# A change to a kernel

A Trainium2 kernel in raw Bass. Each change is traced through the code before it is run; then its result is given, and at the end why.

## The inputs

From the reference program:

~~~python
D_MODEL = 1024
BATCH = 1
SEQ = 256
DEPTH = 1
N_HEADS_A = 8
N_KV_HEADS_A = 2
HEAD_DIM_A = 64
IDX_HEADS = 8
IDX_DIM = 64
TOPK_MAX = 256
Q_BLOCK = 128
CONV_CH = 512
CONV_WIDTH = 31
N_MEM = 256
MEM_HEADS = 4
MEM_HEAD_DIM = 128
N_BRANCHES = 3
N_GROUPS = 4
EXPERTS_PER_GROUP = 8
N_EXPERTS = N_GROUPS * EXPERTS_PER_GROUP
TOP_K_INNER = 2
D_FF_EXPERT = 256
ROPE_THETA = 10000.0
EPS = 1e-6
SPLIT_SIZES = (
    N_HEADS_A * HEAD_DIM_A,
    N_KV_HEADS_A * HEAD_DIM_A,
    N_KV_HEADS_A * HEAD_DIM_A,
    IDX_HEADS * IDX_DIM,
    IDX_DIM,
    IDX_HEADS,
    2 * CONV_CH,
    MEM_HEADS * MEM_HEAD_DIM,
    N_BRANCHES * D_MODEL,
)
IN_COLS = sum(SPLIT_SIZES)
DEPTH_2 = 2
HEAD_DIM = 64
MIX_WIDTH = D_MODEL
ATT_Q_HEADS = (MIX_WIDTH // 2) // HEAD_DIM
ATT_KV_HEADS = 2
ATT_GROUP = ATT_Q_HEADS // ATT_KV_HEADS
ATT_WIDTH = ATT_Q_HEADS * HEAD_DIM
ATT_KV_WIDTH = ATT_KV_HEADS * HEAD_DIM
WINDOW = 128
BLOCK = 128
RWKV_HEADS = (MIX_WIDTH // 4) // HEAD_DIM
N_MOD = 9
def setup_inputs(seed=0):
    out = dict(first_inputs(seed))
    for name, value in second_inputs(seed + 1).items():
        if name != "x":
            out[name + "_2"] = value
    return out
def setup_inputs(seed=0):
    import zlib
    import numpy as np
    out = dict(_drawn_inputs(seed))
    spreads = {}
    factors = {'b_gate': 8.0,
     'ln_b': 4.933,
     'g_mem': 3.443,
     'g_qm': 8.0,
     'g_km': 3.572,
     'b_re': 8.0,
     'att_q_gain_2': 7.604,
     'att_k_gain_2': 7.569,
     'att_sinks_2': 12.271,
     'rwkv_w_w2_2': 8.0,
     'rwkv_a0_2': 3.63,
     'rwkv_a_w2_2': 4.054,
     'rwkv_k_k_2': 2.67,
     'rwkv_gn_w_2': 3.482,
     'rwkv_gn_b_2': 21.868}
    for name, (base, spread) in spreads.items():
        noise = np.random.default_rng([zlib.crc32(name.encode()), seed]).standard_normal(out[name].shape)
        drawn = base * np.exp(spread * noise) if base else spread * noise
        out[name] = __import__('jax').numpy.asarray(drawn.astype(out[name].dtype))
    for name, factor in factors.items():
        out[name] = (out[name] * factor).astype(out[name].dtype)
    return out
~~~

## The kernel

This version passes the check below. Parts that the changes do not touch are left out, as marked.

~~~python
import math
from contextlib import ExitStack
from dataclasses import dataclass
import numpy as np
import concourse.bass as bass
from concourse import mybir
P = 128
D = 1024
KD = D // P
T = 256
NT = T // P
EPS = 1e-6
# ... lines 13 to 24 left out
CHUNK = 64
# ... lines 26 to 32 left out
def _constants():
# ... lines 34 to 53 left out
    row, tok = p[:, None] % CHUNK, np.arange(CHUNK)[None, :]
    strict, incl = (row < tok).astype(np.float32), (row <= tok).astype(np.float32)
    eyes = (row == tok).astype(np.float32)
    levels = []
    for m in (1, 2, 4, 8, 16, 32):
        blk = row // (2 * m) == tok // (2 * m)
        levels.append((blk & (row % (2 * m) < m) & (tok % (2 * m) >= m)).astype(np.float32))
    reset = np.tile((np.arange(T) % CHUNK != 0).astype(np.float32), (P, 1))
# ... lines 62 to 65 left out
    parts = dict(ones=ones, small=small, eye=eye, half=half, rot=rot, dup0=dup0, dup1=dup1, cos=cos,
                 sin=sin, causal0=causal0, causal1=causal1, window1=window1, strict=strict, incl=incl, eyes=eyes,
                 reset=reset, before=(p[:, None] < p[None, :]).astype(np.float32),
                 iota=np.tile(p.astype(np.float32), (P, 1)), **{f"level{n}": v for n, v in enumerate(levels)})
    at, where = 0, {}
# ... lines 71 to 84 left out
SEMAPHORES = {
    "const_in": "constants", **{f"x_in{n}": "two chunks of the tokens' features" for n in range(KD // 2)},
    "mem_in": "the memory's features", "first_in": "the first norms' gains",
    "zeros": "zeros for products that nobody reads",
    "vectors_in": "the other small inputs", "const_more": "the other constants",
    **{f"slab{s}_in": "a weight slab in this slot" for s in range(SLOTS)},
    **{f"ada_in{r}": "a piece of w_ada in this place" for r in range(4)}, "out_written": "the result is in DRAM",
    "d_in0": "the down weights of an even unit", "d_in1": "those of an odd one",
    "for_act": "a product for ScalarE", "for_dve": "a product for VectorE", "for_gather": "a chunk of gathered h",
    "read_by_act": "ScalarE has read one and written what came of it",
    "read_by_dve": "VectorE has read one and written what came of it",
    "up_done": "gate|up of a step", "half_mid": "a unit's first four chunks of up weights are used",
    "tr_done": "a step's activations, turned", "down_done": "a unit's part of the output",
    "bank_done": "one of the first three banks of a part's output is complete",
    "scattered": "a group's output is added to its tokens", "c_in": "c in every partition",
    "y_done": "the recurrence's output is complete",
    "act_step": "a step of its own chain", "c_act": "silu(c) in every partition",
    "mem_sq": "squares of the memory", "mem_sum": "their sum over the chunks",
    "sq": "two chunks of squares, or one of the last two of a norm", "sq_pair": "the sum of two chunks of squares", "rs": "reciprocal norms", "ki_sq": "squares of the index key",
    "qka_sq": "squares of attention queries and key", "qkm_sq": "squares of memory queries and keys",
    "rl_ready": "rectified index logits", "glu_in": "conv value and gate", "att_exp": "exponentials and sums",
    "att_pT": "transposed probabilities", "oa_ready": "sparse attention output", "om_ready": "memory attention output",
    "swa_ready": "window attention output", "ob_ready": "conv branch output", "ob_gate": "its sigmoid", "memh_used": "memory keys and values are projected", "router_exp": "the router's exponentials",
    "silu_ready": "silu of a gate block", "praw_ready": "RWKV projections", "lora_in": "low-rank inputs",
    "sw_ready": "decay and rate sigmoids", "kk_sq": "squares of the removal key", "att_sq": "squares of q and k",
    "w_ready": "decay products", "sconv_in": "short conv inputs", "m1_ready": "first half of a doubling",
    "r_ready": "a chunk's right-hand side", "yc_sq": "squares of the centred output",
    "kdup_ready": "keys on both partition halves",
    "uhi_ready": "the high part of half of a unit's up weights", "dhi_ready": "that of its down weights",
    "gt_hi": "a step's turned activations, high part (or whole, for a gathered tile)",
    "hg_high": "the high part of a chunk of the gathered h", "y_copied": "half of a group's output, on chip",
    "tok_ready": "h by tokens",
    "h_high": "the high part of a chunk of the normalised residual",
    "in_high": "the high part of the first norm's output, then of a chunk of the gated sum",
    "ulo_ready": "the low part of half of a unit's up weights", "dlo_ready": "that of its down weights",
    "gt_lo": "a step's turned activations, low part", "hg_low": "a chunk of the gathered h, low part",
    "h_split": "both parts of a chunk of the normalised residual",
    "in_split": "both parts of the first norm's output, then of a chunk of the gated sum",
    "dve_step": "a step of its own chains", "hn": "a chunk of the normalised residual",
    "memh": "a chunk of the normalised memory", "memh_all": "all of it, its source is free",
    "rs_used": "the reciprocal norms are used", "ki_normed": "index key, normed", "idx_roped": "index queries and key",
    "qka_normed": "queries and key, normed", "rl_used": "rectified logits are used", "qa_roped": "queries, rotated",
    "ka_roped": "key, rotated", "dsa_mask": "the mask of selected keys", "qkm_normed": "memory queries and keys, normed",
    "conv_y": "convolution output", "att_max": "scaled scores and their maxima", "att_p": "probabilities",
    "yc_ready": "centred output", "yn_ready": "scaled output", "merged": "gated sum of the branches",
    "x_ready": "a chunk of the residual", "router_max": "the groups' maximum",
    "router_top2": "the two best experts' logits", "goh_ready": "each token's group, one-hot",
    "ids_ready": "the groups in the order of work", "perm_ready": "the gathering matrices",
    "cin_ready": "combine weights within a token's group", "cg_ready": "those of the gathered tokens",
    "phi_ready": "the high part of a slab of a split projection", "plo_ready": "and its low part",
    "gut": "a step's hidden activations", "ada_step": "128 sums of adaLN, a column",
    "state_ready": "the recurrent state",
    "pm_ready": "token-shifted projections", "kk_raw": "removal key before its norm", "cs_ready": "summed log decays",
    "kk_sum": "its clamped squared norm", "bonus_in": "r k r_k", "rwkv_in": "the recurrence's operands",
# ... lines 139 to 145 stand in the diff
GATHER_PLACES = 3
GATES_PLAIN = 2
VALUES = P + 8
FIRST = P + 8
SCORES_AT = {2: (0, 1), 3: (2, 3), 4: (4, 5), 5: (6, 7)}
GATE_SLABS, OUT_SLABS, MIX_SLABS = (24 - GATES_PLAIN) // 2, 4, 6
STAGE1_SLABS = GATE_SLABS + OUT_SLABS
@dataclass
class Unit:
    kind: str
    group: int
    x: int
    seg: int
    u: int
    steps: list
    halves: list
def plan():
# ... lines 163 to 166 left out
    for seg, members in enumerate(kinds):
        here, s0 = [], s
        for n, (kind, group, x) in enumerate(members):
# ... lines 170 to 197 left out
COUPLED = {1: ("BT", "kap", "al", "strict"), 2: ("C1T", "be", "rho", "incl"), 3: ("C2T", "kap", "rho", "incl")}
class Seen:
    def __init__(self):
        self.n, self.i, self.per, self.at = {}, None, {}, {}
# ... lines 202 to 207 left out
        self.i, self.per, self.at = i, per, dict(self.n)
# ... lines 209 to 215 left out
def build(nc, a, out, dbg=None):
    F = mybir.dt.float32
# ... lines 218 to 223 left out
    with ctx:
        def sb(name, shape):
            return ctx.enter_context(nc.sbuf_tensor(name, shape, F))
        S = {name: ctx.enter_context(nc.semaphore(name)) for name in SEMAPHORES}
# ... lines 228 to 231 left out
        at, part = 0, {}
        for name, n in VECTORS:
            part[name] = vectors[:, at:at + n]
            at += n
        par0, par1, par2, taps, b_ada, bbc = (part[n] for n in ("par0", "par1", "par2", "taps", "b_ada", "bbc"))
        router = part["router"].rearrange("p (k c) -> p k c", k=KD)
        lora_wa, lora_g = (part[n].rearrange("p (l t) -> p l t", l=LAYERS) for n in ("lora_wa", "lora_g"))
# ... lines 239 to 256 left out
        bank = [ctx.enter_context(nc.psum_tensor(f"bank{i}", [P, 512], F)) for i in range(8)]
# ... lines 258 to 305 left out
        permT = [rsB[:, 0:T], rsB[:, T:2 * T], part["router"][:, 0:T]]
# ... lines 307 to 317 left out
        B2 = layout(0, q=(4, T), k=(T,), kdup=(2, T), v=(NT, P), praw=(8, 1 + T),
                    pm=(8, T), W=(2, T), gB=(2, T), sw=(2, T), csp=(2, T), Winv=(2, T), Wprev=(2, T), aa=(2, T),
                    kk=(2, T), al=(2, T), be=(2, T), kap=(2, T), rho=(2, T), bon=(2, T),
                    ysh=(8, T), AT=(2, 512), BT=(2, 512), Tm=(2, 512), TT=(2, 512), off=(2, 512),
                    M1=(2, 512), R=(T,), state=(2, P), cb=(2, T), cc=(2, T), ch=(2, T), cu=(2, 2 + T),
# ... lines 323 to 325 left out
        for n, name in enumerate(("vt", "bt", "kt", "negU")):
# ... lines 327 to 330 left out
        CB = 4 * CHUNK
        HALVES = (slice(0, CHUNK), slice(CHUNK, P))
# ... lines 333 to 336 left out
        def blocks(v):
            return v.rearrange("p (a b) -> p a b", b=CHUNK)
        decays = B2["sw"].offset - region[:, 0:1].offset
        for n, name in enumerate(("sc", "pr")):
# ... lines 341 to 398 left out
        def place(s):
            return bank[s % (2 if unit_of(s).seg == 0 else 4)]
# ... lines 401 to 408 left out
        GROUPS = [(t, h) for t in range(NT) for h in (0, 1, 4, 5)]
# ... lines 410 to 416 left out
        def _(pe):
            w = Seen()
            n_slab = [0]
            def mm(o, lhsT, rhs, start=False):
                return nc.tensor.matmul(o, lhsT, rhs, start=start, stop=True, skip_group_check=True)
            def product(consumer):
# ... lines 423 to 431 left out
                return bank[b]
# ... lines 433 to 437 left out
            def ring_free(b):
                who, k = next((r for n, r in reversed(list(enumerate(ring))) if n % RING == b), (None, 0))
# ... lines 440 to 478 left out
            def projection_split(w_hi, x_hi, x_lo):
                here = {}
                def block(b):
# ... lines 482 to 484 left out
                    cols = slice((b % 2) * P, (b % 2 + 1) * P)
# ... lines 486 to 494 left out
            def project_split(blocks, w_hi, x_hi, x_lo, paced=None, high=None, consumer="act"):
                for b in blocks:
                    if b % 2 == 0:
                        hi, lo = split_slab(b // 2, w_hi)
                    if paced and b == 0:
                        places = [product(consumer)[:, 0:T] for _ in range(2)]
                        for kc in range(KD):
                            pe.wait_ge(S[high], w(high))
                            for x, ps in enumerate(places):
                                cols = slice(x * P, (x + 1) * P)
# ... lines 505 to 507 left out
                            for x, ps in enumerate(places):
# ... lines 509 to 514 left out
                    cols = slice((b % 2) * P, (b % 2 + 1) * P)
# ... lines 516 to 548 left out
            def attention(groups, q, kdup, v, pr, pT, mem=False, sink=False):
# ... lines 550 to 571 left out
                def output(g):
# ... lines 573 to 588 left out
            def attend(groups, *args, **kw):
                scores, turn, output = attention(groups, *args, **kw)
# ... lines 591 to 680 left out
            def down_few(unit, middle=None):
# ... lines 682 to 688 left out
                for j in range(2):
                    for half in range(2):
                        o, cols = bank[2 + half][:, :], slice(half * 512, (half + 1) * 512)
# ... lines 692 to 699 left out
            def scatter(i):
                pe.wait_ge(S["y_copied"], 2 * i)
                for d in range(KD):
                    m = mm(bank[4 + d // 2][:, (d % 2) * T:(d % 2 + 1) * T], y_few[:, d * P:(d + 1) * P],
# ... lines 704 to 893 left out
            own = attention(GROUPS, B1["qa"], B1["kdup"], B1["va"], B1["pr"], B1["pT"])
            mem = attention(MEM_GROUPS, B1["qm"], B1["km"], B1["vm"], B1["pr"], B1["pT"], mem=True)
            both = [(own, g) for g in range(len(GROUPS))] + [(mem, g) for g in range(len(MEM_GROUPS))]
            for i in range(len(both) + 2):
# ... lines 898 to 911 left out
                if i >= 2:
                    (_, _, output), g = both[i - 2]
                    output(g)
# ... lines 915 to 938 left out
            for n, (mat, t, c) in enumerate((("ones", 0, 0), ("ones", 1, 0), ("before", 0, 1), ("ones", 0, 2),
# ... lines 940 to 950 left out
            for group in ((0, 1), (2,)):
                ps = product("act")
                for n, i in enumerate(group):
# ... lines 954 to 969 left out
            for l in range(LAYERS):
                for part in range(2):
                    norm_sum_paired()
                    keep_warm(6)
                    if part == 0:
# ... lines 975 to 980 left out
                    short = projection(hT, 4, "act")
                    short(0)
# ... lines 983 to 1005 left out
                    for b in range(1, SHORT_FIRST):
                        short(b)
                    pe.wait_ge(S["ab_ready"], w("ab_ready"))
                    def coupling(left, right):
                        places = [product("dve") for _ in range(2)]
                        for x in range(4):
                            t, c = x // 2, x % 2
                            for rows in HALVES:
                                tok = slice(t * P + rows.start, t * P + rows.stop)
                                for g, heads in enumerate(HALVES):
                                    m = mm(places[g][rows, x * CHUNK:(x + 1) * CHUNK], V[left][heads, c, tok],
                                           V[right][heads, c, tok], x == 0)
                                    if x == 3 and rows.start:
                                        m.then_inc(S["for_dve"], 1)
                    def chunk_products(ps, left, right, at=0, first=True):
                        for x in range(4):
                            for rows in HALVES:
                                X = slice(x * CHUNK, (x + 1) * CHUNK)
                                m = mm(ps[rows, at + x * CHUNK:at + (x + 1) * CHUNK], left[rows, X],
                                       right[rows, X] if right is not None else C("eyes")[rows, :],
# ... lines 1026 to 1037 left out
                    scores, turn, output = attention(GROUPS, V["q"], V["kdup"], V["v"], V["pr"], V["pT"],
                                                      sink=True)
                    short(SHORT_FIRST)
# ... lines 1041 to 1043 left out
                    for lev in range(1, 6):
# ... lines 1045 to 1050 left out
                        if lev == 1:
# ... lines 1052 to 1054 left out
                            short(SHORT_FIRST + 1)
# ... lines 1056 to 1068 left out
                        if lev > 1:
                            output(lev - 2)
# ... lines 1071 to 1075 left out
                        for j in range(KD):
                            m = mm(ps[:, 0:P], last[0][:, j, (b % 2) * P:(b % 2 + 1) * P], hT[:, j, t * P:(t + 1) * P],
                                   j == 0)
                        m.then_inc(S["for_act"], 1)
                        if b % 2 and t:
                            used("for_act")
                    for c4 in range(T // CHUNK):
                        t, rows = c4 // 2, HALVES[c4 % 2]
                        tok = slice(c4 * CHUNK, (c4 + 1) * CHUNK)
                        X = [slice((2 * t + h // 2) * CHUNK, (2 * t + h // 2 + 1) * CHUNK) for h in range(4)]
                        if c4 == 0:
                            pe.wait_ge(S["solve_ready"], w("solve_ready"))
                        ps = product("act")
                        for h in range(4):
                            mm(ps[rows, h * 64:(h + 1) * 64], chunks("BT", h % 2)[rows, X[h]],
                               V["vt"][rows, t, h * 64:(h + 1) * 64], h == 0)
                        pe.wait_ge(S["state_ready"], w("state_ready"))
                        for c in range(2):
# ... lines 1094 to 1101 stand in the diff
                        for h in range(4):
                            m = mm(ps[rows, h * 64:(h + 1) * 64], inverse("TT", h % 2)[rows, X[h]],
                                   V["R"][rows, h * 64:(h + 1) * 64], h == 0)
                        m.then_inc(S["for_dve"], 1)
                        def outputs(left, right):
                            for h in range(4):
# ... lines 1108 to 1122 stand in the diff
                        if c4 == 3:
                            m.then_inc(S["y_done"], 1)
                        if 5 + c4 < len(GROUPS):
                            scores(5 + c4)
                        output(4 + c4)
                    pe.wait_ge(S["swa_ready"], w("swa_ready"))
                    pe.wait_ge(S["conv_ready"], w("conv_ready"))
                    parts = [V["o"][:, j, :] for j in range(4)] + [V["yr"][:, j, :] for j in range(2)] \
                        + [V["cy"][:, j, :] for j in range(2)]
                    slabs, places = [], []
                    def out_early(b):
                        if b % 2 == 0:
                            slabs.append(arrive().rearrange("p (k c) -> p k c", k=KD))
                        places.append(product("dve"))
                        for j in (0, 1, 2, 3, 6, 7):
                            mm(places[b][:, 0:T], slabs[b // 2][:, j, (b % 2) * P:(b % 2 + 1) * P], parts[j], j == 0)
                    out_early(0)
                    pe.wait_ge(S["y_ready"], w("y_ready"))
                    mm(bank[7][:, :], C("half"), V["W"], True).then_inc(S["y_mean"], 1)
                    out_early(1)
                    pe.wait_ge(S["yc_sq"], w("yc_sq"))
                    pair_sum(sq[:, 0:2, :])
# ... lines 1145 to 1162 left out
        def _(act):
# ... lines 1164 to 1172 left out
            def take():
                act.wait_ge(S["for_act"], w("for_act"))
                return bank[next(banks)]
            def read(ins):
                ins.then_inc(S["read_by_act"], 1)
                w("read_by_act")
# ... lines 1179 to 1181 left out
            def evac(dst, src_cols=None, func=ACT.Copy, shape=None, **kw):
# ... lines 1183 to 1186 left out
                read(nc.scalar.activation(dst, src, func, **kw))
            def rsqrt_of(ps_ap, dst, scale, bias, sem=None):
# ... lines 1189 to 1193 left out
                read(ins)
# ... lines 1195 to 1197 left out
                started.add("rs")
# ... lines 1199 to 1217 left out
            def attention(groups, sc, pr, pT, o, mem=False, sink=None):
# ... lines 1219 to 1229 left out
                def turned(g):
                    n = 2 * width[groups[g][0]]
                    ps = take()
                    read(nc.scalar.activation(pT[:, g % 2, 0:n], ps[:, 0:n], ACT.Copy))
                    act.wait_ge(S["read_by_act"], w.n["read_by_act"])
                    act.sem_inc(S["att_pT"], 1)
                def output(g):
# ... lines 1237 to 1245 left out
                    read(nc.scalar.activation(dst, src.rearrange("p (a b) -> p a b", a=2), ACT.Copy))
                return exps, turned, output
            def attend(groups, sc, pr, pT, o, sem, **kw):
                exps, turned, output = attention(groups, sc, pr, pT, o, **kw)
                for g in range(len(groups) + 1):
                    if g < len(groups):
                        exps(g)
                    if g:
                        turned(g - 1)
                        output(g - 1)
# ... lines 1256 to 1290 left out
            def moe():
# ... lines 1292 to 1302 left out
                def copy_y(i):
# ... lines 1304 to 1306 left out
                    nc.scalar.activation(y_few[:, 0:512], bank[2][:, :], ACT.Copy).then_inc(S["y_copied"], 1)
                for kc in range(KD):
# ... lines 1309 to 1311 left out
                    nc.scalar.activation(hg_hi[:, kc, :], bank[2 + 2 * (kc % GATHER_PLACES)][:, 0:GS], ACT.Copy)\
# ... lines 1313 to 1368 left out
            for n, x in enumerate(range(0, KD, 2)):
# ... lines 1370 to 1390 left out
            read(nc.scalar.activation(B1["wi"], both[:, :, P:VALUES], ACT.Copy, scale=8 ** -0.5))
            def index_scores(g):
# ... lines 1393 to 1397 left out
                read(nc.scalar.activation(B1["rl"][:, g % 2, :, 0:wd],
# ... lines 1399 to 1465 left out
            own = attention(GROUPS, B1["sc"], B1["pr"], B1["pT"], B1["oa"])
            mem = attention(MEM_GROUPS, B1["sc"], B1["pr"], B1["pT"], B1["om"], mem=True)
            both = [(own, g) for g in range(len(GROUPS))] + [(mem, g) for g in range(len(MEM_GROUPS))]
            for i in range(len(both) + 2):
# ... lines 1470 to 1475 left out
                if i >= 2:
                    (_, _, output), g = both[i - 2]
                    output(g)
# ... lines 1479 to 1512 left out
            for l in range(LAYERS):
# ... lines 1514 to 1532 left out
                short = [V[dst][:, c, :] for dst in ("cb", "cc", "ch") for c in range(2)]
# ... lines 1534 to 1577 left out
                exps, turned, output = attention(GROUPS, V["sc"], V["pr"], V["pT"], V["o"], sink=l)
# ... lines 1579 to 1595 left out
                for c4 in range(4):
                    rows = HALVES[c4 % 2]
# ... lines 1598 to 1621 left out
        def _(dve):
# ... lines 1623 to 1628 left out
            def read(ins):
                ins.then_inc(S["read_by_dve"], 1)
                dve.wait_ge(S["read_by_dve"], w("read_by_dve"))
            def step(ins):
                ins.then_inc(S["dve_step"], 1)
                w("dve_step")
            def later(k=0):
                dve.wait_ge(S["dve_step"], w.n["dve_step"] - k)
# ... lines 1637 to 1639 left out
            def norm(src, gain, dst, sem="hn", bias=None, split=False, hi=h_hi, lo=h_lo):
                dve.wait_ge(S["rs"], w("rs"))
                for j in range(KD + 3):
                    if j < KD:
                        ins = V_.scalar_tensor_tensor(dst[:, j, :], src[:, j, :], gain(j), rsB[:, 0:T],
# ... lines 1645 to 1752 left out
            def ada_piece(seg, p):
                l, c0, _, rate = ADA_PLAN[seg]
                o, r = 72 * l + c0 + p, p % (2 * rate)
                part = (ffn_ada if seg else moe_ada)[r]
# ... lines 1757 to 1759 left out
            def add_output(seg, gate, name, k):
                for x in range(4):
# ... lines 1762 to 1770 left out
                    for d in (2 * x, 2 * x + 1):
                        V_.scalar_tensor_tensor(xT[:, d, :], bank[4 + x][:, (d % 2) * T:(d % 2 + 1) * T], gate(d),
                                                xT[:, d, :], ALU.mult, ALU.add).then_inc(S["x_ready"], 1)
                dve.wait_ge(S["x_ready"], w("x_ready", KD))
            def moe():
# ... lines 1776 to 1793 left out
                def copy_y(i):
# ... lines 1795 to 1797 left out
                    V_.tensor_copy(y_few[:, 512:1024], bank[3][:, :]).then_inc(S["y_copied"], 1)
# ... lines 1799 to 1869 left out
            def modulation(l, parts):
# ... lines 1871 to 1873 left out
                made = slice(at + lo, at + lo + n)
                link(V_.tensor_tensor(ada[:, made], ada[:, made], b_ada[:, made], ALU.add))
                for s in parts:
                    tile, ga, _ = par_at(("g_ffn1_2", "g_mix_2", "g_ffn2_2")[s], l)
                    link(V_.scalar_tensor_tensor(modg[:, l * 6 + s, :],
                                                 ada[:, at + (3 * s + 1) * 8:at + (3 * s + 2) * 8],
                                                 1.0, tile[:, ga:ga + 8], ALU.add, ALU.mult))
                    f = 1.0 if s == 1 else 0.5
                    link(V_.tensor_scalar(modg[:, l * 6 + 3 + s, :],
                                          ada[:, at + (3 * s + 2) * 8:at + (3 * s + 3) * 8],
                                          1.0, f, ALU.add, ALU.mult))
# ... lines 1885 to 1889 left out
            for n in (4, 2, 1):
                link(V_.tensor_tensor(sq[:, 0:n, :], sq[:, 0:n, :], sq[:, n:2 * n, :], ALU.add))
# ... lines 1892 to 1902 left out
            def index_score(g):
# ... lines 1904 to 1906 left out
                for j in range(2):
# ... lines 1908 to 1911 left out
                    else:
                        link(V_.scalar_tensor_tensor(dst, src, wcol, dst, ALU.mult, ALU.add))
                dve.sem_inc(S["rl_used"], 1)
            def best_keys(t):
                wd = P * (t + 1)
                pick = B1["pick"][:, t, 0:wd]
                link(V_.tensor_tensor(pick, B1["score"][:, t, 0:wd], C(f"causal{t}"), ALU.add))
# ... lines 1919 to 1922 left out
                link(V_.scalar_tensor_tensor(B1["amask"][:, t, 0:wd], pick, -NEG, C(f"causal{t}"),
                                             ALU.mult, ALU.add))
# ... lines 1925 to 1932 left out
            for k in range(TAPS):
                if k in SCALES_AT:
                    later()
# ... lines 1936 to 1941 left out
                if k in ROPES_AT:
                    later()
# ... lines 1944 to 1950 left out
                for c in range(4):
                    src, tap = B1["u"][:, c, k:k + T], taps[:, k * 4 + c:k * 4 + c + 1]
                    if k == 0:
                        step(V_.tensor_scalar(B1["y"][:, c, :], src, tap, col("conv_b", c), ALU.mult, ALU.add))
                    else:
                        later(3)
                        step(V_.scalar_tensor_tensor(B1["y"][:, c, :], src, tap, B1["y"][:, c, :],
                                                     ALU.mult, ALU.add))
            later()
# ... lines 1960 to 1971 left out
            for c in range(4):
                ins = V_.scalar_tensor_tensor(B1["y"][:, c, :], ps[:, 0:T], -1.0 / 512, B1["y"][:, c, :],
                                              ALU.mult, ALU.add)
                if c < 3:
                    step(ins)
            later()
            read(ins)
# ... lines 1979 to 1985 left out
            later()
# ... lines 1987 to 1989 left out
            for c in range(4):
                m = V_.scalar_tensor_tensor(B1["ob"][:, c, :], B1["y"][:, c, :], col("ln_b", c), B1["ob"][:, c, :],
                                            ALU.add, ALU.mult)
# ... lines 1993 to 1995 left out
            def merge(br, d):
                ps = take()
                g = B1["gate"][:, br * KD + d, :]
                if br == 1:
                    read(V_.tensor_tensor(B1["merged"][:, d, :], g, ps[:, 0:T], ALU.mult))
                else:
                    read(V_.tensor_tensor(B1["tmp"][:, 0:T], g, ps[:, 0:T], ALU.mult))
                    link(V_.tensor_tensor(B1["merged"][:, d, :], B1["merged"][:, d, :], B1["tmp"][:, 0:T],
                                          ALU.add))
            own = attention(GROUPS, B1["sc"], B1["pr"], 64 ** -0.5, lambda t: B1["amask"][:, t, 0:P * (t + 1)])
            mem = attention(MEM_GROUPS, B1["sc"], B1["pr"], P ** -0.5, None, mem=True)
            both = [(own, g) for g in range(len(GROUPS))] + [(mem, g) for g in range(len(MEM_GROUPS))]
# ... lines 2008 to 2028 left out
            def residual(gate, ahead=None):
                for d in range(KD):
# ... lines 2031 to 2033 left out
                    if gate is None:
                        read(V_.tensor_tensor(xT[:, d, :], xT[:, d, :], ps[:, 0:T], ALU.add))
                    else:
                        read(V_.scalar_tensor_tensor(xT[:, d, :], ps[:, 0:T], gate(d), xT[:, d, :],
                                                     ALU.mult, ALU.add))
# ... lines 2039 to 2043 left out
            later()
# ... lines 2045 to 2051 left out
            read(V_.tensor_tensor(route2("lg", 36), ps[:, 0:128].rearrange("p (a b) -> p a b", a=2)[:, :, 0:36],
                                  b3(bbc[:, 0:36], NT), ALU.add))
# ... lines 2054 to 2056 left out
            later()
# ... lines 2058 to 2062 left out
            later()
# ... lines 2064 to 2074 left out
            link(V_.tensor_reduce(g0, g0m, AX, ALU.add))
            link(V_.tensor_scalar(id_up, iota4, g0, None, ALU.add))
            link(V_.tensor_scalar(id_wrap, id_up, 4.0, -4.0, ALU.is_ge, ALU.mult))
            link(V_.tensor_tensor(ids[0:1, 0:4], id_up[0:1, :], id_wrap[0:1, :], ALU.add))
            dve.sem_inc(S["ids_ready"], 1)
            read(V_.tensor_tensor(route2("place4", 4), ps[:, 4:12].rearrange("p (a b) -> p a b", a=2), route2("goh", 4),
                                  ALU.mult))
            router_low(1, KD)
            step(V_.tensor_reduce(route2("place", 1), route2("place4", 4), AX, ALU.add))
            link(V_.tensor_reduce(route2("gid", 1), route2("gid4", 4), AX, ALU.add))
            link(V_.tensor_scalar(route2("far", 1), route2("gid", 1), g0, None, ALU.subtract))
            link(V_.tensor_scalar(route2("wrap", 1), route2("far", 1), 0.0, 4.0, ALU.is_lt, ALU.mult))
            link(V_.tensor_tensor(route2("far", 1), route2("far", 1), route2("wrap", 1), ALU.add))
# ... lines 2088 to 2092 left out
            later()
            dve.sem_inc(S["perm_ready"], 1)
            for t in range(NT):
                step(V_.tensor_reduce(route("ein", t, 8), elog[:, t, :].rearrange("p (g e) -> p e g", g=N_GROUP),
                                      AX, ALU.add))
            later()
            for t in range(NT):
                step(V_.max(route("e8", t, 8), route("ein", t, 8)))
            later()
# ... lines 2102 to 2107 left out
            later()
# ... lines 2109 to 2111 left out
            link(V_.scalar_tensor_tensor(route2("d", 1), route2("e21", 1), 1.0, route2("gsum", 1), ALU.add, ALU.mult))
# ... lines 2113 to 2118 left out
            link(V_.tensor_tensor(route2("cin", 8), route2("cin", 8), second, ALU.add))
# ... lines 2120 to 2123 left out
            read(V_.tensor_copy(cg, ps[:, 0:24]))
            up_low(1)
            moe()
            for l in range(LAYERS):
# ... lines 2128 to 2131 left out
                def flat(nm):
                    return V[nm].rearrange("p a b -> p (a b)")
# ... lines 2134 to 2142 left out
                link(V_.memset(flat("state"), 0.0))
# ... lines 2144 to 2146 left out
                for b in (6, 7, 2, 3, 0, 1, 4, 5):
                    step(V_.scalar_tensor_tensor(V["pm"][:, b, :], V["ysh"][:, b, :], col("rwkv_mu_2", b, l),
                                                 V["praw"][:, b, 1:1 + T], ALU.mult, ALU.add))
                later()
# ... lines 2151 to 2154 left out
                later()
                dve.sem_inc(S["kk_raw"], 1)
                dve.wait_ge(S["sw_ready"], w("sw_ready"))
                for c in range(2):
                    step(V_.tensor_tensor_scan(V["cs"][:, c, :], C("reset"), V["sw"][:, c, :], 0.0, ALU.mult, ALU.add))
                later()
                link(V_.tensor_tensor(flat("csp"), flat("cs"), flat("sw"), ALU.subtract))
                dve.sem_inc(S["cs_ready"], 1)
                ps = take()
                read(V_.tensor_scalar(rsB[:, :], ps[:, :], 1e-24, float(2 ** KK_SHIFT), ALU.max, ALU.mult))
# ... lines 2165 to 2168 left out
                later()
                link(V_.scalar_tensor_tensor(k_, V["ysh"][:, 2:4, :], 1.0, k_, ALU.add, ALU.mult))
# ... lines 2171 to 2173 left out
                later()
                dve.sem_inc(S["bonus_in"], 1)
                dve.wait_ge(S["rs"], w("rs"))
                link(V_.tensor_tensor(flat("kk"), flat("kk"), rsB[:, :], ALU.mult))
                dve.sem_inc(S["rs_used"], 1)
                dve.wait_ge(S["w_ready"], w("w_ready"))
                step(V_.tensor_tensor(flat("al"), flat("kk"), flat("Wprev"), ALU.mult))
                step(V_.tensor_tensor(flat("csp"), flat("kk"), flat("aa"), ALU.mult))
                later()
                link(V_.tensor_tensor(flat("be"), flat("csp"), flat("Winv"), ALU.mult))
                dve.sem_inc(S["ab_ready"], 1)
                step(V_.tensor_tensor(V["kap"], k_, V["Winv"], ALU.mult))
                step(V_.tensor_tensor(V["rho"], r_, V["W"], ALU.mult))
                later()
                dve.sem_inc(S["rwkv_in"], 1)
                def couple(dst, mask):
                    for g in range(2):
                        ps = take()
                        read(V_.tensor_tensor(blocks(chunks(dst, g)), blocks(ps[:, 0:CB]), b3(C(mask), 4), ALU.mult))
# ... lines 2193 to 2203 left out
                read(V_.tensor_tensor(flat("bon"), ps[:, :], v_.rearrange("p a b -> p (a b)"), ALU.mult))
# ... lines 2205 to 2210 left out
                later()
# ... lines 2212 to 2214 left out
                for c in range(2):
                    for c4 in range(4):
                        step(V_.tensor_copy(tiny[:, 24 + c * 4 + c4:25 + c * 4 + c4],
                                            V["W"][:, c, (c4 + 1) * CHUNK - 1:(c4 + 1) * CHUNK]))
                later()
                scaled, probabilities = attention(GROUPS, V["sc"], V["pr"], 64 ** -0.5,
                                                  lambda t: C("causal0") if t == 0 else C("window1"), sink=l)
                for lev in range(1, 6):
# ... lines 2223 to 2225 left out
                    for g in range(2):
                        ps = take()
                        at = 0 if lev < 5 else CB
                        read(V_.tensor_tensor(V["Tm"][:, g, at:2 * CB], V["Tm"][:, g, at:2 * CB], ps[:, at:2 * CB],
# ... lines 2230 to 2233 left out
                        dve.sem_inc(S["solve_ready"], 1)
                    probabilities(lev - 1)
                def short_conv(c):
                    dve.wait_ge(S["sconv_in"], w("sconv_in"))
                    u, y = V["cu"][:, c, :], V["cy"][:, c, :]
                    link(V_.tensor_tensor(u[:, 2:2 + T], V["cc"][:, c, :], V["ch"][:, c, :], ALU.mult))
                    link(V_.tensor_scalar(y, u[:, 0:T], col("conv_w_2", c, l), None, ALU.mult))
                    for k in (1, 2):
                        link(V_.scalar_tensor_tensor(y, u[:, k:k + T], col("conv_w_2", 2 * k + c, l), y,
                                                     ALU.mult, ALU.add))
                    link(V_.tensor_tensor(y, y, V["cb"][:, c, :], ALU.mult))
                for c4 in range(4):
                    t, r0 = c4 // 2, (c4 % 2) * CHUNK
                    ps = take()
                    read(V_.tensor_scalar(V["negU"][r0:r0 + CHUNK, t, :], ps[r0:r0 + CHUNK, 0:T], -1.0, None, ALU.mult))
                    dve.sem_inc(S["u_ready"], 1)
                    if c4:
# ... lines 2251 to 2257 stand in the diff
                                                         ALU.mult, ALU.mult))
                        later()
                        dve.sem_inc(S["state_ready"], 1)
                    if 5 + c4 < len(GROUPS):
                        scaled(5 + c4)
                    if c4 == 2:
                        short_conv(0)
                short_conv(1)
                dve.sem_inc(S["conv_ready"], 1)
                dve.wait_ge(S["y_done"], w("y_done"))
                link(V_.tensor_copy(flat("W"), bank[7][:, :]))
                dve.sem_inc(S["y_ready"], 1)
                dve.wait_ge(S["y_mean"], w("y_mean"))
                link(V_.scalar_tensor_tensor(flat("W"), bank[7][:, :], -1.0 / 64, flat("W"), ALU.mult, ALU.add))
                dve.sem_inc(S["yc_ready"], 1)
                dve.wait_ge(S["rs"], w("rs"))
                for c in range(2):
                    step(V_.scalar_tensor_tensor(V["W"][:, c, :], V["W"][:, c, :], col("rwkv_gn_w_2", c, l),
                                                 rsB[:, c * T:(c + 1) * T], ALU.mult, ALU.mult))
                later()
                dve.sem_inc(S["rs_used"], 1)
                for c in range(2):
                    step(V_.scalar_tensor_tensor(V["W"][:, c, :], V["W"][:, c, :], col("rwkv_gn_b_2", c, l),
                                                 V["bon"][:, c, :], ALU.add, ALU.add))
                later()
                link(V_.tensor_tensor(flat("yr"), flat("W"), flat("gB"), ALU.mult))
# ... lines 2284 to 2291 left out
        def _(sp):
# ... lines 2293 to 2317 left out
            def stream(members, source, gate_sem=None):
# ... lines 2319 to 2323 left out
                for n, unit in enumerate(members):
# ... lines 2325 to 2386 left out
            def source(unit, which):
# ... lines 2388 to 2390 left out
                part = "w_ffn1" if unit.seg % 2 else "w_ffn2"
                m = a[part + ("_in_2" if which == "up" else "_out_2")]
# ... lines 2393 to 2405 left out
        def _(pool):
            w = Seen()
            def pair_squares():
                for x in range(3):
                    pool.wait_ge(S["sq"], w("sq"))
                    nc.gpsimd.tensor_tensor(sq[:, 2 * x, :], sq[:, 2 * x, :], sq[:, 2 * x + 1, :], ALU.add)\
# ... lines 2412 to 2423 left out
def slabs(v, blocks):
    rows = []
    for columns in blocks:
        b = np.concatenate([v[:, c0:c1] for c0, c1 in columns], axis=1)
        b = b.reshape(-1, P, b.shape[1]).transpose(1, 0, 2).reshape(P, -1)
        rows.append(np.pad(b, ((0, 0), (0, SLAB - b.shape[1]))))
    return np.concatenate(rows, axis=0)
# ... lines 2431 to 2440 left out
    row = np.concatenate([g["b_rg"][0], g["b_re"][0], g["att_sinks_2"].reshape(-1)])
# ... lines 2442 to 2490 left out
~~~

## The check

Each version is built for the chip and then run in the instruction-level simulator with its race detector on. The run must end, and the outputs must be finite and agree with the reference within bounds. A version can fail by a data race, a semaphore race, a deadlock, NaN or inf, wrong values, a read of memory that it has not written, or a refusal by the build. The simulator fills memory that was never written with NaN and refuses most reads of bytes that still belong to an earlier tile.

## Change 1, to the kernel above

~~~diff
--- before.py
+++ after.py
@@ -139,7 +139,7 @@
     "att_normed": "q and k, normed", "ab_ready": "the first coupling's operands",
     "att_rs": "reciprocal norms of q or k", "off_ready": "off-diagonal blocks", "solve_ready": "the inverses",
     "tt_ready": "the inverses of pairs", "u_ready": "a chunk's solution", "y_ready": "the output on chip", "y_mean": "its sums", "mix_ready": "RWKV output",
-    "conv_ready": "short convolution's output",
+    "conv_ready": "short convolution's output", "rho_done": "the state's part of a chunk's output",
 }
 SHORT_FIRST, OUT_EARLY = 2, 4
 FFN_UNITS = 11
@@ -1094,8 +1094,10 @@
                             m = mm(ps[rows, c * P:(c + 1) * P], V["al"][:, c, tok], V["state"][:, c, :])
                         m.then_inc(S["for_act"], 1)
                         for c in range(2):
-                            mm(bank[7][:, c * T + c4 * CHUNK:c * T + (c4 + 1) * CHUNK], V["state"][:, c, :],
-                               V["rho"][:, c, tok], c4 == 0 and c == 0)
+                            for heads in HALVES:
+                                m = mm(bank[7][heads, c * T + c4 * CHUNK:c * T + (c4 + 1) * CHUNK],
+                                       V["state"][heads, c, heads], V["rho"][heads, c, tok], c4 == 0 and c == 0)
+                        m.then_inc(S["rho_done"], 1)
                         short_half(4 + c4 // 2, c4 % 2)
                         pe.wait_ge(S["r_ready"], w("r_ready"))
                         ps = product("dve")
@@ -1108,15 +1110,16 @@
                                 o = bank[7][HALVES[h % 2], (h // 2) * T + c4 * CHUNK:(h // 2) * T + (c4 + 1) * CHUNK]
                                 m = mm(o, V[left][rows, t, h * 64:(h + 1) * 64], chunks(right, h % 2)[rows, X[h]])
                             return m
+                        pe.wait_ge(S["rho_done"], w("rho_done"))
                         outputs("vt", "C2T")
                         pe.wait_ge(S["u_ready"], w("u_ready"))
                         if c4 < 3:
                             ps = product("dve")
-                            for c in range(2):
-                                mm(ps[:, c * P:(c + 1) * P], V["bt"][rows, t, c * P:(c + 1) * P],
-                                   V["negU"][rows, t, c * P:(c + 1) * P], c == 0)
-                                m = mm(ps[:, c * P:(c + 1) * P], V["kt"][rows, t, c * P:(c + 1) * P],
-                                       V["vt"][rows, t, c * P:(c + 1) * P])
+                            for x, (left, right) in enumerate((("kt", "vt"), ("bt", "negU"))):
+                                for h in range(4):
+                                    head = slice(h * CHUNK, (h + 1) * CHUNK)
+                                    m = mm(ps[HALVES[h % 2], (h // 2) * CHUNK:(h // 2 + 1) * CHUNK],
+                                           V[left][rows, t, head], V[right][rows, t, head], x == 0 and h < 2)
                             m.then_inc(S["for_dve"], 1)
                         turn(4 + c4)
                         m = outputs("negU", "C1T")
@@ -2251,7 +2254,13 @@
                         probabilities(4 + c4)
                     if c4 < 3:
                         ps = take()
-                        read(V_.tensor_tensor(flat("state"), ps[:, 0:T], flat("state"), ALU.add))
+                        for heads in HALVES:
+                            own = V["state"][heads, :, heads]
+                            step(V_.tensor_tensor(own, ps[heads, 0:P].rearrange("p (a b) -> p a b", a=2), own,
+                                                  ALU.add))
+                        later()
+                        dve.sem_inc(S["read_by_dve"], 1)
+                        w("read_by_dve")
                         for c in range(2):
                             step(V_.scalar_tensor_tensor(V["state"][:, c, :], V["state"][:, c, :],
                                                          tiny[:, 24 + c * 4 + c4:25 + c * 4 + c4], C("half"),
~~~

### Trace

1. The diff by hunk, in order:
- SEMAPHORES gains `rho_done`.
- The rho product into `bank[7]` goes from one full 128-row matmul per c to two 64x64 matmuls per c, and the last one increments `rho_done`.
- PE waits on `rho_done` before `outputs("vt", "C2T")`.
- The state product goes from `ps[:, c*P:(c+1)*P]` (256 columns, cross-head blocks included) to four 64x64 blocks in `ps[heads, 0:128]`, kt/vt first and bt/negU second.
- DVE adds only the diagonal blocks into `state` with two `step`s and `later()`, then `dve.sem_inc(S["read_by_dve"], 1)` and `w("read_by_dve")`.

2. Rho values. The old product was `state[:, c, :]` (K=128, M=128) by `rho[:, c, tok]`. The new one takes rows `heads` and columns `heads`. They agree only if the off-diagonal blocks of `state` are zero. `link(V_.memset(flat("state"), 0.0))` zeroes them at the start of each part. The DVE add now touches only `V["state"][heads, :, heads]`, and the scaling multiplies the whole tile by `tiny` and `C("half")`. Zero stays zero, so the values match. The `al` product still reads all 128 columns, which are all initialised.

3. Written bits of bank 7. At c4=0, c=0, heads 0:64 the start flag is set and clears quadrants 0 and 1. Then heads 64:128 with start clears quadrants 2 and 3. The Trainium skill's PSUM page limits the clear to the quadrants written, so the first half survives. c=1 has start False: columns 256:320 find clear bits and overwrite. At c4=1 columns 64:128 are also clear and overwrite. At c4=3 columns 192:256 and 448:512 behave likewise. `outputs` then accumulates on set bits at the same addresses: h=1 gives partitions 64:128, columns `c4*64`, which rho wrote with c=0, heads 1. h=3 matches c=1. All 512 columns in all quadrants are covered before `y_done`.

4. State product, c4=0, rows 0:64, t=0. x=0: h=0 writes `ps[0:64, 0:64]` with start; h=1 writes `ps[64:128, 0:64]` with start, in other quadrants; h=2 and h=3 write columns 64:128 without start and overwrite on clear bits. x=1 (bt/negU) has no start and accumulates on all four. The sum is kt'vt + bt'negU per head, the diagonal blocks of the old sum. Both operands begin at the same partition `rows`, and the outputs begin at 0 or 64, the form `outputs` already has. All eight share one row tile, so they raise no row-tile question among themselves.

5. DVE shapes. `own` for heads 0:64 is [64, 2, 64]: c, then columns 0:64. `ps[heads, 0:P]` rearranged with a=2 is [64, 2, 64], where a = h//2 = c. For heads 64:128 partition and column are both the odd head. The shapes agree. One input is PSUM and one SBUF, so the limit of one PSUM tensor input holds. Both adds start in the same quadrant as their output.

6. Is the DVE synchronisation whole? The old `read` attached the increment and waited for it. Now the two `step`s increment `dve_step`, and `later()` waits for its full count, so both adds are complete. Only then does the sequencer run `sem_inc` on `read_by_dve`, so PE cannot reuse the bank early. The total per chunk is still one, and `w` advances the count once. The previous `read` had waited for its own value, so no engine increment is outstanding when the `sem_inc` happens, and the next `read` is issued after it. The scaling reads `state` after `later()`. This closes.

7. WAR on `state`. DVE overwrites it after the `for_dve` of the state product. The rho matmuls read it earlier. PE waits `rho_done` before `vt` and before the state product, so their completion is known as well. The `al` reads precede rho in PE order, and matmuls complete in program order.

8. Count of `rho_done`. One increment per c4 and one `w("rho_done")` per c4, both on PE. The wait depends only on matmuls issued before it, so no cycle forms. It stands after `r_ready`, which needs only ACT work on the `for_act` product, issued earlier. One extra semaphore is small against the 256 on the core, of which some are reserved, and about 130 names are listed.

9. Row tiles in bank 7. Rho heads 1 is tile (64,64), quadrants 2 and 3. At c4=0 `outputs("vt")` has rows 0:64, and h=1,3 write quadrants 2 and 3 from row tile 0. These are different row tiles on one bank x quadrant, the forbidden pair. `pe.wait_ge(S["rho_done"], ...)` separates them. At c4=1 rows are 64:128 and rho heads 0 meets h=0,2; the same wait covers it.

10. The reverse pair: negU of c4=0 (rows 0:64, h=3 into quadrants 2 and 3) against rho of c4=1 (tile (64,64)). Does a semaphore order them? `state_ready` rests on a state product issued before negU, and `att_pT` on a turn issued before it too, so the printed waits do not. Between them on PE stand `scores`, `output`, BT and then both `al` matmuls. The latter take `V["al"][:, c, tok]` against `V["state"][:, c, :]`, K=128, occupying every row group. Rho needs row groups that `al` is using, and `al` needs those negU used. With starts and completions in program order, negU and rho should not be in the array together. The old rho was itself full-row and separated the halves in the same manner. Whether the race detector accepts this is not printed; it remains a doubt, not a fault.

11. First rho of a part: bank 7 was last read by DVE in `add_output`. `state_ready` comes from later DVE work in the next part, after the waits in that stream, so the start-flag clear is safe. `keep_warm` is left out and not judged.

12. Names. On DVE, `own` rebinds an earlier tuple already consumed in `both`. On PE, `x`, `left`, `right` and `head` are local loop names; `outputs` has its own parameters.

13. Weighing: algebra, bits, shapes and counts agree. The riskiest new access is the half-row rho write into bank 7. Against the following outputs it is closed by the `rho_done` wait. Against the previous negU outputs it is closed only by the full-row `al` matmuls and PE order. The forecast is a pass, with a bank conflict as the remaining risk.

Verdict before the run: it passes the check (chance of passing: 77 in 100).

### Result

The version failed with a data race.

~~~text
PsumBankConflict: PSUM bank conflict (core 0): PE WRITE(bank7) and the earlier PE WRITE(bank7) both use PSUM bank 7, partitions 64-95, and nothing orders them: the earlier instruction is PE instruction #5444 and engine PE is only synchronized with PE instructions through #5440. PSUM collision: two Tensor Engine matmuls from different row tiles (stationary operands at SBUF partitions 0 and 64, tiling mode 64x64) write the same PSUM bank quadrant (partitions 64-127 and 64-127) without ordering. The PE array runs different row tiles of one tiling mode concurrently; on trn2 this is NRT error 1004 (PSUM_COLLISION) at 4 or more fp32 columns per matmul and silently wrong sums at 1-2 columns.
Prior Instruction I-6300 :  PE Matmult out=[dt.float32@bank7_set+33024:[[512, 64], [1, 64]]] in=[dt.float32@region_set+2368:[[25616, 64], [1, 64]], dt.float32@region_set+14536:[[25616, 64], [1, 64]]] start_tensor_calc=False stop_tensor_calc=True tile_size=(64, 64) tile_position=(0, 64) 
Current Instruction I-6319 :  PE Matmult out=[dt.float32@bank7_set+32832:[[512, 64], [1, 64]]] in=[dt.float32@region_set+1651272:[[25616, 64], [1, 64]], dt.float32@region_set+1660744:[[25616, 64], [1, 64]]] start_tensor_calc=False stop_tensor_calc=True tile_size=(64, 64) tile_position=(64, 64) 
~~~

## Trying a fix

Step 10 named this pair. I-6300, tile (0, 64), column 256, is an `outputs` product of c4=0, h=3; I-6319, tile (64, 64), column 64, is rho of c4=1. The half-row rho set it off. PE needs a completion wait on `negU` before each later rho.

~~~diff
--- before.py
+++ after.py
@@ -140,5 +140,5 @@
     "att_rs": "reciprocal norms of q or k", "off_ready": "off-diagonal blocks", "solve_ready": "the inverses",
     "tt_ready": "the inverses of pairs", "u_ready": "a chunk's solution", "y_ready": "the output on chip", "y_mean": "its sums", "mix_ready": "RWKV output",
-    "conv_ready": "short convolution's output", "rho_done": "the state's part of a chunk's output",
+    "conv_ready": "short convolution's output", "rho_done": "the state's part of a chunk's output, then all of it",
 }
 SHORT_FIRST, OUT_EARLY = 2, 4
@@ -1094,4 +1094,6 @@
                             m = mm(ps[rows, c * P:(c + 1) * P], V["al"][:, c, tok], V["state"][:, c, :])
                         m.then_inc(S["for_act"], 1)
+                        if c4:
+                            pe.wait_ge(S["rho_done"], w("rho_done"))
                         for c in range(2):
                             for heads in HALVES:
@@ -1124,4 +1126,6 @@
                         turn(4 + c4)
                         m = outputs("negU", "C1T")
+                        if c4 < 3:
+                            m.then_inc(S["rho_done"], 1)
                         if c4 == 3:
                             m.then_inc(S["y_done"], 1)
~~~

Every later rho now waits for the last `negU` product of the chunk before, whichever row half that used. Each part makes seven increments of `rho_done` and seven waits, strictly alternating on PE, so no increment runs ahead of a wait. No wait needs later work. At c4=3 the product keeps `y_done` alone. The remaining risk is a second fault hidden behind this one, perhaps in the new state update; that weighs little. Chance of passing: 88 in 100.

The patched version passed the check.

The run confirms that a completion wait between one chunk's `negU` products and the next chunk's rho ends the reported conflict, and that no second fault was hidden behind it; the patched version was not run on a chip. The patch cures the fault. It orders each chunk's `negU` products before all of the next chunk's rho, also those that share their row tile.

## Why change 1 failed

The rule that decides is in the message and in the Trainium skill's PSUM page: different row tiles of one tiling mode that write one bank and quadrant need synchronisation by software.

Before the change, rho used all 128 rows, so it was not a 64x64 row tile. The next half-row writes into `bank[7]` came only after the wait on `r_ready`, which likely rests on the `al` product, issued after `negU`.

Whether a chip collides is unclear, because full-row `al` matmuls stand between the pair.

The trace in hindsight. Step 10 went wrong. It named this very pair and found that "the printed waits do not" order it, then argued that negU and rho "should not be in the array together" because `al` occupies every row group. The rule for PSUM writes of different row tiles of one tiling mode asks software for the order, and the check did not take the `al` matmuls as that order. With a completion wait in the patched version, the check passed.

Its remark that the old full-row rho "separated the halves in the same manner" was also unchecked. The new rho stands before `pe.wait_ge(S["r_ready"], w("r_ready"))`, while the old version's next half-row writes, `outputs("vt", "C2T")`, stood after it.

Step 9 applied the rule correctly within a chunk. Step 13 then weighed the open pair as a remaining risk only.

To carry over. When a full-row matmul is split into row tiles that write one PSUM bank and quadrant, check both its predecessor and its successor from the other row tile, across the loop's trips, for a completion wait. An intervening full-row matmul did not count as that order in this check.
